# A change to a kernel

A Trainium2 kernel in raw Bass for eight cores. Each change is traced through the code before it is run; then its result is given, and at the end why.

## The inputs

From the reference program:

~~~python
D_MODEL = 2048
BATCH = 1
SEQ = 8192
DEPTH = 2
MEM_LEN = 256
N_MIXERS = 2
D_FF = 5632
CHUNK = 128
GMLP_WIDTH = 2048
GMLP_GROUPS = 8
GMLP_GROUP_DIM = GMLP_WIDTH // GMLP_GROUPS
CONV_WIDTH = 3
XATTN_HEADS = 4
XATTN_HEAD_DIM = D_MODEL // XATTN_HEADS
RMS_EPS = 1e-6
LN_EPS = 1e-5
kernel_name = "hybrid_gmlp_shortconv_macaron_memxattn"
def setup_inputs(seed: int = 0) -> dict:
    key = jax.random.key(seed)
    ks = iter(jax.random.split(key, 32))
    n_a = (DEPTH + 1) // 2
    n_b = DEPTH // 2
    D, F, E = D_MODEL, D_FF, GMLP_WIDTH
    def w(shape, fan_in):
        return jax.random.normal(next(ks), shape, jnp.float32) * (fan_in ** -0.5)
    def gain(shape):
        return 1.0 + 0.02 * jax.random.normal(next(ks), shape, jnp.float32)
    def bias(shape):
        return 0.02 * jax.random.normal(next(ks), shape, jnp.float32)
    return {
        "x": jax.random.normal(next(ks), (BATCH, SEQ, D), jnp.float32),
        "mem": jax.random.normal(next(ks), (BATCH, MEM_LEN, D), jnp.float32),
        "ffn1_norm": gain((DEPTH, D)),
        "ffn1_w13": w((DEPTH, D, 2 * F), D),
        "ffn1_w2": w((DEPTH, F, D), F),
        "mix_norm": gain((DEPTH, D)),
        "gmlp_w_in": w((n_a, D, 2 * E), D),
        "gmlp_ln_g": gain((n_a, E)),
        "gmlp_ln_b": bias((n_a, E)),
        "gmlp_w_s": w((n_a, GMLP_GROUPS, CHUNK, CHUNK), CHUNK),
        "gmlp_b_s": gain((n_a, GMLP_GROUPS, CHUNK)),
        "gmlp_w_out": w((n_a, E, D), E),
        "conv_w_in": w((n_b, D, 3 * D), D),
        "conv_w": w((n_b, CONV_WIDTH, D), CONV_WIDTH),
        "conv_w_out": w((n_b, D, D), D),
        "xattn_norm": gain((DEPTH, D)),
        "mem_norm": gain((DEPTH, D)),
        "xattn_wq": w((DEPTH, D, D), D),
        "xattn_wkv": w((DEPTH, D, 2 * D), D),
        "xattn_wo": w((DEPTH, D, D), D),
        "ffn2_norm": gain((DEPTH, D)),
        "ffn2_w13": w((DEPTH, D, 2 * F), D),
        "ffn2_w2": w((DEPTH, F, D), F),
        "final_norm": gain((D,)),
    }
~~~

## The kernel

This version passes the check below. Parts that the changes do not touch are left out, as marked.

~~~python
import contextlib
import numpy as np
import concourse.bass as bass
import concourse.mybir as mybir
from concourse.bass_utils import run_bass_kernel_spmd
F32 = mybir.dt.float32
BF16 = mybir.dt.bfloat16
AF = mybir.ActivationFunctionType
ALU = mybir.AluOpType
AX = mybir.AxisListType
D = 2048
KC = 16
HCH = 44
MEM = 256
NCORES = 8
TOWN = 1024
NT = 1026
BL = [(0, 384), (384, 384), (768, 258)]
NB = 3
CHW = [128 * i for i in range(8)] + [NT - 128]
NG, GS = 4, 11
AUX = 22592
SLOTB = 8224
SLOTE = SLOTB // 2
NSLOT = 8
POOLB = AUX + NSLOT * SLOTB
TW = 384
NTS = 5
class Tok:
    __slots__ = ("sem", "val")
    def __init__(self, sem, val):
        self.sem, self.val = sem, val
class Eng:
    def __init__(self, name, sem):
        self.name, self.sem, self.cnt, self.ops, self.seen = name, sem, 0, [], {}
    def wait(self, toks, skip_own=False):
        best = {}
        for t in toks:
            if t is None or (skip_own and t.sem is self.sem):
                continue
            k = id(t.sem)
            if self.seen.get(k, 0) >= t.val:
                continue
            if k not in best or best[k].val < t.val:
                best[k] = t
        for k, t in best.items():
            self.seen[k] = t.val
            self.ops.append(("wait", t.sem, t.val))
    def emit(self, fn, signal=False):
        if signal:
            self.cnt += 1
            self.ops.append(("sig", fn))
            return Tok(self.sem, self.cnt)
        self.ops.append(("op", fn))
        return None
    def replay(self, e):
        for op in self.ops:
            if op[0] == "wait":
                e.wait_ge(op[1], op[2])
            elif op[0] == "op":
                op[1](e)
            elif op[0] == "sig":
                op[1](e).then_inc(self.sem, 1)
            elif op[0] == "dma":
                e.dma_start(out=op[1], in_=op[2]).then_inc(op[3], 16)
class Tracker:
    def __init__(self):
        self.w, self.r, self.birth, self.keys, self.live = {}, {}, {}, {}, []
        self.nreg = 0
    def alloc(self, off, nbytes):
        rid = self.nreg
        self.nreg += 1
        toks, keep = {}, []
        for (o, n, old) in self.live:
            if o < off + nbytes and off < o + n:
                cand = list(self.birth[old])
                for k in self.keys[old]:
                    cand.append(self.w.get(k))
                    cand.extend(self.r.get(k, {}).values())
                for t in cand:
                    if t is not None and (id(t.sem) not in toks or toks[id(t.sem)].val < t.val):
                        toks[id(t.sem)] = t
                if off <= o and o + n <= off + nbytes:
                    continue
            keep.append((o, n, old))
        self.live = keep + [(off, nbytes, rid)]
        self.birth[rid] = list(toks.values())
        self.keys[rid] = set()
        return rid
    def _born(self, k):
        if k[0] in self.keys:
            self.keys[k[0]].add(k)
            return self.birth[k[0]]
        return []
    def deps_read(self, keys):
        out = []
        for k in keys:
            b = self._born(k)
            if k in self.w:
                out.append(self.w[k])
            else:
                out.extend(b)
        return out
    def deps_write(self, keys):
        out = []
        for k in keys:
            b = self._born(k)
            if k in self.w:
                out.append(self.w[k])
            else:
                out.extend(b)
            out.extend(self.r.get(k, {}).values())
        return out
    def did_read(self, keys, tok):
        for k in keys:
            d = self.r.setdefault(k, {})
            cur = d.get(id(tok.sem))
            if cur is None or cur.val < tok.val:
                d[id(tok.sem)] = tok
    def did_write(self, keys, tok):
        for k in keys:
            self.w[k] = tok
            self.r[k] = {}
def build():
    nc = bass.Bass("TRN2", target_bir_lowering=False)
    es = contextlib.ExitStack()
    def din(name, shape):
        return nc.dram_tensor(name, list(shape), F32, kind="ExternalInput").ap()
# ... lines 129 to 151 left out
    out_d = [nc.dram_tensor(f"out_{b}", [128, KC * n], F32, kind="ExternalOutput").ap().rearrange("p (c t) -> p c t", c=KC)
             for b, (_, n) in enumerate(BL)]
    mdr = [nc.dram_tensor(f"mdr_{l}", [4, 128, 4096], BF16, kind="Internal").ap() for l in range(2)]
    vdr = [nc.dram_tensor(f"vdr_{l}", [4, 128, 4096], BF16, kind="Internal").ap() for l in range(2)]
    def sb(name, shape, dt):
        return es.enter_context(nc.sbuf_tensor(name, list(shape), dt))
    X = [sb(f"x{b}_sb", [128, KC, n], F32) for b, (_, n) in enumerate(BL)]
    H = sb("h_sb", [128, KC, NT], BF16)
    P = sb("pool_sb", [128, POOLB // 2], BF16)
    R = sb("r_sb", [128, NT], F32)
    ACC = sb("acc_sb", [128, NT], F32)
    SQ = sb("sq_sb", [128, 2, TW], F32)
    T = sb("t_sb", [128, NTS, TW], F32)
    KT = sb("kt_sb", [128, 4, MEM], BF16)
# ... lines 166 to 168 left out
    gains = sb("gains_sb", [128, 11, 16], F32)
    lngb = sb("lngb_sb", [128, 2, 16], F32)
    cw = sb("cw_sb", [128, 16, 3], F32)
    st = sb("st_sb", [128, 256], F32)
    eps = sb("eps_sb", [128, 2], F32)
    ps = [es.enter_context(nc.psum_tensor(f"ps{i}", [128, 512], F32)) for i in range(8)]
    def pv(off, dt, shape):
        n = int(np.prod(shape))
        size = 2 if dt is BF16 else 4
        assert off % size == 0 and off + n * size <= POOLB
        if dt is BF16:
            ap = P[:, off // 2: off // 2 + n]
        else:
            ap = P[:, off // 2: off // 2 + 2 * n].bitcast(F32)
        if len(shape) == 2:
            ap = ap.rearrange("p (a b) -> p a b", a=shape[0])
        elif len(shape) == 3:
            ap = ap.rearrange("p (a b c) -> p a b c", a=shape[0], b=shape[1])
        return ap
    def sem(name):
        return es.enter_context(nc.semaphore(name))
    PE = Eng("pe", sem("s_pe"))
    ACT = Eng("act", sem("s_act"))
    DVE = Eng("dve", sem("s_dve"))
    POOL = Eng("pool", sem("s_pool"))
    SP = Eng("sp", sem("s_sp"))
    TR = Tracker()
    sem_cnt = {}
    def job(eng, fns, reads=(), writes=()):
        reads, writes = list(reads), list(writes)
        eng.wait(TR.deps_read(reads) + TR.deps_write(writes), skip_own=(eng is PE))
        for fn in fns[:-1]:
            eng.emit(fn)
        tok = eng.emit(fns[-1], signal=True)
        TR.did_read(reads, tok)
        TR.did_write(writes, tok)
        return tok
    def dma(q, out_ap, in_ap, semh, reads=(), writes=()):
        reads, writes = list(reads), list(writes)
        q.wait(TR.deps_read(reads) + TR.deps_write(writes))
        sem_cnt[id(semh)] = sem_cnt.get(id(semh), 0) + 16
        q.ops.append(("dma", out_ap, in_ap, semh))
        tok = Tok(semh, sem_cnt[id(semh)])
        TR.did_read(reads, tok)
        TR.did_write(writes, tok)
        return tok
# ... lines 215 to 217 left out
    def set_ring(order):
        ring["order"], ring["pos"] = list(order), 0
    def slot_off(s):
        return AUX + s * SLOTB if s < NSLOT else (s - NSLOT) * SLOTB
    def next_slot():
        s = ring["order"][ring["pos"] % len(ring["order"])]
        ring["pos"] += 1
        return s
    def load(src, nel, cols):
        s = next_slot()
        rid = TR.alloc(slot_off(s), nel * 2)
        nb = nel // 2048 if nel % 2048 == 0 else 2
        dst = pv(slot_off(s), BF16, [nel])
        dma(POOL, dst.rearrange("p (a b) -> p a b", a=nb), src.rearrange("p (a b) -> p a b", a=nb),
            slot_sems[s], writes=[(rid,)])
        return (rid,), dst.rearrange("p (a b) -> p a b", b=cols)
    bank_next = [0]
    def bank():
        b = bank_next[0]
        bank_next[0] = (b + 1) % 8
        return b
    sq_next = [0]
    t_next = [0]
    def sq_slot():
        s = sq_next[0]
        sq_next[0] = (s + 1) % 2
        return s
    def t_slot():
        s = t_next[0]
        t_next[0] = (s + 1) % NTS
        return s
    def mm(o, l, r, start, stop):
        return lambda e: e.matmul(o, l, r, start=start, stop=stop)
    def pe_task(mms, reads, banks):
        return job(PE, [mm(*m) for m in mms], reads=reads, writes=[("ps", b) for b in banks])
    def act_fn(out, in_, func, **kw):
        return lambda e: e.activation(out=out, in_=in_, func=func, **kw)
    def tt(out, in0, in1, op):
        return lambda e: e.tensor_tensor(out=out, in0=in0, in1=in1, op=op)
    def stt(out, in0, scalar, in1, op0, op1):
        return lambda e: e.scalar_tensor_tensor(out=out, in0=in0, scalar=scalar, in1=in1, op0=op0, op1=op1)
    def ts(out, in0, s1, s2, op0, op1=None):
        if op1 is None:
            return lambda e: e.tensor_scalar(out=out, in0=in0, scalar1=s1, scalar2=None, op0=op0)
        return lambda e: e.tensor_scalar(out=out, in0=in0, scalar1=s1, scalar2=s2, op0=op0, op1=op1)
    def cp(out, in_):
        return lambda e: e.tensor_copy(out=out, in_=in_)
    x_tok = {}
    g_sem = sem("s_gains")
    dma(SP, gains[:, :, :].rearrange("p a b -> p (a b)"), gains_d, g_sem, writes=[("gains",)])
    for b, (t0, n) in enumerate(BL):
        for k in range(4):
            xs = sem(f"s_x{b}_{k}")
# ... lines 271 to 279 left out
    def flush_pend():
        while pend:
            pend.pop(0)()
    def square_add(src, skey, acc, akey, n, first):
        if first:
            job(ACT, [act_fn(acc, src, AF.Square)], reads=[skey], writes=[akey])
            return
        s = sq_slot()
        job(ACT, [act_fn(SQ[:, s, :n], src, AF.Square)], reads=[skey], writes=[("sq", s)])
        pend.append(lambda: job(DVE, [tt(acc, acc, SQ[:, s, :n], ALU.add)],
                                reads=[("sq", s), akey], writes=[akey]))
    def post(d, b, gi, on=None):
        t0, n = BL[b]
        xs = X[b][:, d, :]
        if gi is not None:
            h, g = H[:, d, t0:t0 + n], gains[:, gi, d:d + 1]
            fn = ts(h, xs, g, None, ALU.mult) if on is DVE else act_fn(h, xs, AF.Copy, scale=g)
            job(on or ACT, [fn], reads=[("x", d, b), ("gains",)], writes=[("h", d, b)])
        flush_pend()
        square_add(xs, ("x", d, b), ACC[:, t0:t0 + n], ("acc", b), n, d == 0)
    def split(acc, akey, n):
        s = t_slot()
        v = T[:, s, :].bitcast(BF16)
        hi, lo = v[:, 0:n], v[:, TW:TW + n]
        job(DVE, [cp(hi, acc)], reads=[akey], writes=[("t", s)])
        job(DVE, [tt(lo, acc, hi, ALU.subtract)], reads=[akey, ("t", s)], writes=[("t", s)])
        return ("t", s), hi, lo
    def inv_rms(out, okey, bk, n):
        job(ACT, [act_fn(out, ps[bk][:, :n], AF.Sqrt, bias=eps[:, 0:1], scale=1.0)],
            reads=[("ps", bk), ("eps",)], writes=[okey])
        job(DVE, [lambda e: e.reciprocal(out=out, in_=out)], reads=[okey], writes=[okey])
    RT = st[:, 0:9]
    def split_sums(blocks):
        flush_pend()
        return [(b, split(ACC[:, BL[b][0]:BL[b][0] + BL[b][1]], ("acc", b), BL[b][1])) for b in blocks]
    def wide_stats(parts):
        made = []
        for b, (k, hi, lo) in parts:
            bk, n = bank(), BL[b][1]
            pe_task([(ps[bk][:, :n], onesD[:, :], hi, True, False), (ps[bk][:, :n], onesD[:, :], lo, False, True)],
                    [("onesD",), k], [bk])
            made.append((b, bk, n))
        for b, bk, n in made:
            inv_rms(R[:, BL[b][0]:BL[b][0] + n], ("r", b), bk, n)
    def token_stats(parts):
        bk = bank()
        mms = []
        for ch, w in enumerate(CHW):
            b = min(ch // 3, 2)
            _, hi, lo = parts[b][1]
            o = w - BL[b][0]
            mms.append((ps[bk][:, ch:ch + 1], hi[:, o:o + 128], onesD[:, 0:1], True, False))
            mms.append((ps[bk][:, ch:ch + 1], lo[:, o:o + 128], onesD[:, 0:1], False, True))
        pe_task(mms, [("onesD",)] + [k for _, (k, _, _) in parts], [bk])
        inv_rms(RT, ("rt",), bk, 9)
    def stats(blocks):
        wide_stats(split_sums(blocks))
    def add_to_x(d, b, bk, scale):
        t0, n = BL[b]
        xs = X[b][:, d, :]
        if scale == 1.0:
            fn = tt(xs, ps[bk][:, :n], xs, ALU.add)
        else:
            fn = stt(xs, ps[bk][:, :n], scale, xs, ALU.mult, ALU.add)
        job(DVE, [fn], reads=[("ps", bk), ("x", d, b)], writes=[("x", d, b)])
    def hkeys(b):
        return [("h", kc, b) for kc in range(KC)]
    def proj(W, wk, c0, b, first=True):
        t0, n = BL[b]
        bk = bank()
        pe_task([(ps[bk][:, :n], W[:, kc, c0:c0 + 128], H[:, kc, t0:t0 + n], kc == 0, kc == KC - 1)
                 for kc in range(KC)], [wk] + hkeys(b), [bk])
        return bk
    def times_r(b, bk, rr=None, rkey="r"):
        t0, n = BL[b]
        s = t_slot()
        rr = R if rr is None else rr
        job(DVE, [tt(T[:, s, :n], ps[bk][:, :n], rr[:, t0:t0 + n], ALU.mult)],
            reads=[("ps", bk), (rkey, b)], writes=[("t", s)])
        return s
    def out_proj(w_d, gfn, gkeys, nxt, order):
        set_ring(order)
        for q in range(8):
            wk, W = load(w_d[q], 4096, 256)
            for dd in range(2):
                d = 2 * q + dd
                for b, (t0, n) in enumerate(BL):
                    bk = bank()
                    pe_task([(ps[bk][:, :n], W[:, kc, dd * 128:(dd + 1) * 128], gfn(kc, b), kc == 0, kc == KC - 1)
                             for kc in range(KC)], [wk] + gkeys(b), [bk])
                    add_to_x(d, b, bk, 1.0)
                    post(d, b, nxt)
    def memory_side(l, gmi, s_mn, s_st):
        parts = []
        for i in range(2):
            s = next_slot()
            rid = TR.alloc(slot_off(s), 8192)
            v = pv(slot_off(s), F32, [8, MEM])
            dma(SP, v, memT_d[:, 8 * i:8 * i + 8, :], hslot_sems[s], writes=[(rid,)])
            parts.append(((rid,), v))
        src = [(parts[c // 8][0], parts[c // 8][1][:, c % 8, :]) for c in range(KC)]
        sc = TR.alloc(slot_off(s_st), 4096)
        SC = pv(slot_off(s_st), F32, [4, MEM])
        acc, rr = SC[:, 0, :], SC[:, 1, :]
        hi, lo = (pv(slot_off(s_st) + 2048 + 512 * i, BF16, [MEM]) for i in range(2))
        flush_pend()
        for c in range(KC):
            square_add(src[c][1], src[c][0], acc, (sc, 0), MEM, c == 0)
            flush_pend()
        job(DVE, [cp(hi, acc)], reads=[(sc, 0)], writes=[(sc, 2)])
        job(DVE, [tt(lo, acc, hi, ALU.subtract)], reads=[(sc, 0), (sc, 2)], writes=[(sc, 3)])
        yield
        bk = bank()
        pe_task([(ps[bk][:, :MEM], onesD[:, :], hi, True, False), (ps[bk][:, :MEM], onesD[:, :], lo, False, True)],
# ... lines 394 to 396 left out
        MN = pv(slot_off(s_mn), BF16, [KC, MEM])
# ... lines 398 to 401 left out
        for h in range(4):
            for side in range(2):
# ... lines 404 to 414 left out
                for dh in range(2):
                    wk, W = load((wq_d, wo_d)[side][l][2 * h + dh], 4096, 1024)
                    if side == 0:
                        M = pv(slot_off(s_st), BF16, [KC, MEM])
                        for d2 in range(4):
# ... lines 420 to 422 left out
                            c = dh * 8 + 2 * d2
                            job(ACT, [act_fn(M[:, c:c + 2, :], ps[bk][:, :].rearrange("p (a b) -> p a b", a=2), AF.Copy,
                                             scale=512.0 ** -0.5)], reads=[("ps", bk)], writes=[(stg, dh, d2)])
                    else:
                        M = pv(slot_off(s_st), BF16, [2, D])
                        for d2 in range(4):
                            mc, nb = d2 // 2, d2 % 2
                            bk = bank()
                            pe_task([(ps[bk][:, :], KT[:, jc, mc * 128:(mc + 1) * 128], W[:, jc, nb * 512:(nb + 1) * 512],
                                      jc == 0, jc == 3) for jc in range(4)], [wk] + kk, [bk])
                            c = dh * 1024 + nb * 512
                            job(ACT, [act_fn(M[:, mc, c:c + 512], ps[bk][:, :], AF.Copy)],
                                reads=[("ps", bk)], writes=[(stg, dh, d2)])
                    yield
                dst = (mdr, vdr)[side][l][h]
                dma(SP, dst.rearrange("p (a b) -> p a b", a=2),
                    pv(slot_off(s_st), BF16, [2, 2048]), st_sem,
                    reads=[(stg, dh, d2) for dh in range(2) for d2 in range(4)], writes=[("dr", l, side, h)])
    def ffn(l, f, nxt, first=False, side=None, last=False):
        hid = TR.alloc(0, GS * NT * 2)
        HID = pv(0, BF16, [GS, NT])
        def unit(jl, W, wk, b):
            t0, n = BL[b]
            gb = proj(W, wk, 0, b)
            ub = proj(W, wk, 128, b)
            return gb, ub
        def finish(jl, b, gb, ub):
            t0, n = BL[b]
            s = times_r(b, gb)
            job(ACT, [act_fn(T[:, s, :n], T[:, s, :n], AF.Silu)], reads=[("t", s)], writes=[("t", s)])
            u = times_r(b, ub)
            job(DVE, [tt(HID[:, jl, t0:t0 + n], T[:, s, :n], T[:, u, :n], ALU.mult)],
                reads=[("t", s), ("t", u)], writes=[(hid, jl, b)])
        for g in range(NG):
            j0 = 0
            if g == 0:
                wk, W = load(w13_d[(l, f)][0], 4096, 256)
                if first:
                    POOL.wait([x_tok[(1, 2)]])
                for b in range(NB):
                    if first:
                        for d in range(KC):
                            post(d, b, 0, on=DVE if d % 2 else ACT)
                        gb, ub = unit(0, W, wk, b)
                        stats([b])
                        finish(0, b, gb, ub)
                if not first:
                    parts = split_sums([0, 1, 2])
                    held = [unit(0, W, wk, 0)]
                    wide_stats(parts)
                    for b in range(NB):
                        if b + 1 < NB:
                            held.append(unit(0, W, wk, b + 1))
                        finish(0, b, *held[b])
                j0 = 1
            for jl in range(j0, GS):
                wk, W = load(w13_d[(l, f)][g * GS + jl], 4096, 256)
                gbs = [proj(W, wk, 0, b) for b in range(NB)]
                sl = []
                for b, (t0, n) in enumerate(BL):
                    s = times_r(b, gbs[b])
                    job(ACT, [act_fn(T[:, s, :n], T[:, s, :n], AF.Silu)], reads=[("t", s)], writes=[("t", s)])
                    sl.append(s)
                for b, (t0, n) in enumerate(BL):
                    ub = proj(W, wk, 128, b)
                    u = times_r(b, ub)
                    job(DVE, [tt(HID[:, jl, t0:t0 + n], T[:, sl[b], :n], T[:, u, :n], ALU.mult)],
                        reads=[("t", sl[b]), ("t", u)], writes=[(hid, jl, b)])
                if side is not None and not (g == 0 and jl < 3):
                    next(side, None)
            lastg = g == NG - 1
            def down(W2, wk, dd, d, b):
                t0, n = BL[b]
                bk = bank()
                pe_task([(ps[bk][:, :n], W2[:, hc, dd * 128:(dd + 1) * 128], HID[:, hc, t0:t0 + n], hc == 0, hc == GS - 1)
                         for hc in range(GS)], [wk] + [(hid, hc, b) for hc in range(GS)], [bk])
                add_to_x(d, b, bk, 0.5)
            if lastg and last:
                ws = [load(w2_d[(l, f)][g * 8 + q], GS * 256, 256) for q in range(8)]
                todo = []
                for b in range(NB):
                    for d in range(KC):
                        wk, W2 = ws[d // 2]
                        down(W2, wk, d % 2, d, b)
                        post(d, b, None)
                        job(ACT, [act_fn(X[b][:, d, :], X[b][:, d, :], AF.Copy, scale=gains[:, 10, d:d + 1])],
                            reads=[("x", d, b), ("gains",)], writes=[("x", d, b)])
                        if d == 1 and b > 0:
                            stats([b - 1])
                            todo = final_steps(b - 1)
                        elif d > 1 and todo:
                            todo.pop(0)()
                stats([NB - 1])
                for fn in final_steps(NB - 1):
                    fn()
# ... lines 518 to 529 left out
    def final_steps(b):
        t0, n = BL[b]
        def step(k):
            cs = slice(4 * k, 4 * k + 4)
            xk = [("x", c, b) for c in range(4 * k, 4 * k + 4)]
            job(DVE, [tt(X[b][:, cs, :], X[b][:, cs, :], R[:, t0:t0 + n].unsqueeze(1).to_broadcast([128, 4, n]), ALU.mult)],
                reads=xk + [("r", b)], writes=xk)
            dma(SP, out_d[b][:, cs, :], X[b][:, cs, :], o_sem, reads=xk)
        return [(lambda k=k: step(k)) for k in range(4)]
    def gmlp(nxt):
        CHB = [min(ch // 3, 2) for ch in range(9)]
        vr = TR.alloc(0, 16 * 1152 * 2)
        V = pv(0, BF16, [16, 1152])
        so = slot_off(2)
        cr = TR.alloc(so, 8192)
        C = pv(so, F32, [16, 128])
# ... lines 546 to 553 left out
        dma(SP, TrF, trilT_d, sems[2], writes=[(wr, 2)])
        dma(SP, TrFt, trilTt_d, sems[3], writes=[(wr, 3)])
# ... lines 556 to 559 left out
        S = st[:, 16:160].rearrange("p (c k q) -> p c k q", c=9, k=2)
        mom = st[:, 160:178].rearrange("p (c k) -> p c k", c=9)
        nv, vv, rstd, nmr = (st[:, 178 + 9 * i:187 + 9 * i] for i in range(4))
        def evac_v(q, ch, bk):
            v = V[:, 2 * q:2 * q + 2, ch * 128:(ch + 1) * 128]
            vk = [(vr, 2 * q, ch), (vr, 2 * q + 1, ch)]
            job(ACT, [act_fn(v, ps[bk][:, :256].rearrange("p (a b) -> p a b", a=2), AF.Gelu,
                             scale=RT[:, ch:ch + 1], accum_out=S[:, ch, 0, q:q + 1])],
                reads=[("ps", bk), ("rt",)], writes=vk + [("s", ch, 0, q)])
            s_ = sq_slot()
            job(ACT, [act_fn(SQ[:, s_, :256].rearrange("p (a b) -> p a b", a=2), v, AF.Square,
                             accum_out=S[:, ch, 1, q:q + 1])], reads=vk, writes=[("sq", s_), ("s", ch, 1, q)])
        def layer_norm():
# ... lines 573 to 576 left out
            job(DVE, [tt(nv, nv, mom[:, :, 1], ALU.subtract)], reads=[("mom",), ("nv",)], writes=[("nv",)])
            job(ACT, [act_fn(vv, nv, AF.Sqrt, bias=eps[:, 1:2], scale=-1.0)],
                reads=[("nv",), ("eps",)], writes=[("vv",)])
            job(DVE, [lambda e: e.reciprocal(out=rstd, in_=vv)], reads=[("vv",)], writes=[("rstd",)])
            job(DVE, [stt(nmr, mom[:, :, 0], -1.0, rstd, ALU.mult, ALU.mult)],
                reads=[("mom",), ("rstd",)], writes=[("nmr",)])
            for ch in range(9):
                v = V[:, :, ch * 128:(ch + 1) * 128]
                vk = [(vr, fc, ch) for fc in range(KC)]
                job(DVE, [ts(v, v, rstd[:, ch:ch + 1], nmr[:, ch:ch + 1], ALU.mult, ALU.add)],
                    reads=vk + [("rstd",), ("nmr",)], writes=vk)
        parts = split_sums([0, 1, 2])
        for q in range(8):
            wk, W = load(gv_d[q], 4096, 256)
            held = []
            for ch, w in enumerate(CHW):
                bk = bank()
                pe_task([(ps[bk][:, :256], H[:, kc, w:w + 128], W[:, kc, :], kc == 0, kc == KC - 1) for kc in range(KC)],
                        [wk] + hkeys(CHB[ch]), [bk])
                held.append((ch, bk))
                if q == 0 and ch < 3:
                    if ch < 2:
                        continue
                    token_stats(parts)
                for a in held:
                    evac_v(q, *a)
                held = []
            if q == 0:
                wide_stats(parts)
            if q == 1:
                job(DVE, [tt(WsT[:, g, :], WsF[:, g, :], TrF, ALU.mult) for g in range(8)],
                    reads=[(wr, 0), (wr, 2)], writes=[(wr, 4)])
                job(DVE, [tt(WsTt[:, g, :], WsFt[:, g, :], TrFt, ALU.mult) for g in range(8)],
                    reads=[(wr, 1), (wr, 3)], writes=[(wr, 5)])
            if q == 2:
# ... lines 612 to 622 left out
        def project_u(fc):
            if fc % 2 == 0:
                made["w"] = load(gu_d[fc // 2], 4096, 256)
            wk, W = made["w"]
            made[fc] = [proj(W, wk, (fc % 2) * 128, b) for b in range(NB)]
        project_u(0)
        project_u(1)
        for fc in range(KC):
# ... lines 631 to 638 left out
            for b, (t0, n) in enumerate(BL):
# ... lines 640 to 642 left out
                mms = [(ps[bk][:, i * 128:(i + 1) * 128], V[:, fc, ch * 128:(ch + 1) * 128], WsT[:, g, :], True, True)
                       for i, ch in enumerate(chs)]
                if b == 2:
                    mms.append((ps[bk][:, 256:258], V[:, fc, 1024:1152], WsTt[:, g, :], True, True))
                    chs = chs + [8]
                pe_task(mms, [(wr, 4), (wr, 5)] + [(vr, fc, ch) for ch in chs], [bk])
                s = t_slot()
                m = nch * 128
                fns = [stt(T[:, s, :m].rearrange("p (a b) -> p a b", b=128),
                           ps[bk][:, :m].rearrange("p (a b) -> p a b", b=128), lngb[:, 0, fc:fc + 1],
                           C[:, fc, :].unsqueeze(1).to_broadcast([128, nch, 128]), ALU.mult, ALU.add)]
                if b == 2:
                    fns.append(stt(T[:, s, 256:258], ps[bk][:, 256:258], lngb[:, 0, fc:fc + 1], C[:, fc, 0:2],
                                   ALU.mult, ALU.add))
                job(DVE, fns, reads=[("ps", bk), ("lngb",), (cr, fc)], writes=[("t", s)])
                job(DVE, [tt(V[:, fc, t0:t0 + n], T[:, s, :n], T[:, us[b], :n], ALU.mult)],
                    reads=[("t", s), ("t", us[b])], writes=[(vr, fc, ch) for ch in chs])
        out_proj(go_d, lambda kc, b: V[:, kc, BL[b][0]:BL[b][0] + BL[b][1]],
                 lambda b: [(vr, fc, ch) for fc in range(KC) for ch in ([6, 7, 8] if b == 2 else range(3 * b, 3 * b + 3))],
                 nxt, [4, 5, 6, 7, 2, 3, 2, 3])
    def xattn(l, nxt):
        mk, vk = [], []
        for h in range(4):
            rid = TR.alloc(slot_off(4 + h), 8192)
            dma(SP, pv(slot_off(4 + h), BF16, [2, 2048]), mdr[l][h].rearrange("p (a b) -> p a b", a=2),
                hslot_sems[4 + h], reads=[("dr", l, 0, h)], writes=[(rid,)])
            mk.append((rid,))
        for h in range(4):
            rid = TR.alloc(slot_off(h), 8192)
            dma(SP, pv(slot_off(h), BF16, [2, 2048]), vdr[l][h].rearrange("p (a b) -> p a b", a=2),
                hslot_sems[h], reads=[("dr", l, 1, h)], writes=[(rid,)])
            vk.append((rid,))
        M = pv(slot_off(4), BF16, [4 * SLOTE]).rearrange("p (h k) -> p h k", h=4)[:, :, 0:4096] \
            .rearrange("p h (c m) -> p h c m", c=KC)
        VW = [pv(slot_off(h), BF16, [2, D]) for h in range(4)]
        pt = TR.alloc(0, 8 * NT * 2)
        PT = pv(0, BF16, [8, NT])
        pb = [TR.alloc(8 * NT * 2 + 2048 * i, 2048) for i in range(2)]
        PB = [pv(8 * NT * 2 + 2048 * i, BF16, [1024]) for i in range(2)]
        sm = st[:, 16:48].rearrange("p (i k h) -> p i k h", i=2, k=4)
        def scores(ch):
            w, b = CHW[ch], min(ch // 3, 2)
            bk = [bank(), bank()]
            pe_task([(ps[bk[i]][:, :].rearrange("p (a b) -> p a b", a=2), H[:, kc, w:w + 128], M[:, 2 * i:2 * i + 2, kc, :],
                      kc == 0, kc == KC - 1) for kc in range(KC) for i in range(2)], mk + hkeys(b), bk)
            return bk
        def softmax(ch, bk):
            z = ch % 2
            mx, nb, su, rs = (sm[:, z, k, :] for k in range(4))
            for i in range(2):
                job(DVE, [lambda e, i=i: e.tensor_reduce(out=mx[:, 2 * i:2 * i + 2],
                                                         in_=ps[bk[i]][:, :].rearrange("p (a b) -> p a b", a=2),
                                                         axis=AX.X, op=ALU.max)],
                    reads=[("ps", bk[i])], writes=[("mx", z, i)])
            job(DVE, [ts(nb, mx, RT[:, ch:ch + 1], -1.0, ALU.mult, ALU.mult)],
                reads=[("mx", z, 0), ("mx", z, 1), ("rt",)], writes=[("nb", z)])
            for h in range(4):
                job(ACT, [act_fn(PB[z][:, h * 256:(h + 1) * 256], ps[bk[h // 2]][:, (h % 2) * 256:(h % 2 + 1) * 256],
                                 AF.Exp, scale=RT[:, ch:ch + 1], bias=nb[:, h:h + 1], accum_out=su[:, h:h + 1])],
                    reads=[("ps", bk[h // 2]), ("rt",), ("nb", z)], writes=[(pb[z], h), ("su", z, h)])
            job(DVE, [lambda e: e.reciprocal(out=rs, in_=su)], reads=[("su", z, h) for h in range(4)], writes=[("rs", z)])
            job(DVE, [ts(PB[z][:, h * 256:(h + 1) * 256], PB[z][:, h * 256:(h + 1) * 256], rs[:, h:h + 1], None, ALU.mult)
                      for h in range(4)], reads=[("rs", z)] + [(pb[z], h) for h in range(4)],
                writes=[(pb[z], h) for h in range(4)])
        def turn(ch):
            z, bk = ch % 2, bank()
            pst = ps[bk][:, :].bitcast(BF16)
            job(PE, [(lambda e, k=k: e.transpose(pst[:, k * 128:(k + 1) * 128], PB[z][:, k * 128:(k + 1) * 128], ident[:, :]))
                     for k in range(8)], reads=[("ident",)] + [(pb[z], h) for h in range(4)], writes=[("ps", bk)])
            src = pst.rearrange("p (k t) -> p k t", k=8)
            if ch < 8:
                job(DVE, [cp(PT[:, :, ch * 128:(ch + 1) * 128], src)], reads=[("ps", bk)], writes=[(pt, ch)])
            else:
                job(DVE, [cp(PT[:, :, 1024:1026], src[:, :, 126:128])], reads=[("ps", bk)], writes=[(pt, ch)])
        parts = split_sums([0, 1, 2])
        for ch in range(9):
            bk = scores(ch)
            if ch == 0:
                token_stats(parts)
            softmax(ch, bk)
            if ch > 0:
                turn(ch - 1)
        for b, (t0, n) in enumerate(BL):
            chs = [6, 7, 8] if b == 2 else list(range(3 * b, 3 * b + 3))
            for d in range(KC):
                bk = bank()
                pe_task([(ps[bk][:, :n], VW[k // 2][:, k % 2, d * 128:(d + 1) * 128], PT[:, k, t0:t0 + n], k == 0, k == 7)
                         for k in range(8)], vk + [(pt, ch) for ch in chs], [bk])
                add_to_x(d, b, bk, 1.0)
                post(d, b, nxt)
                if b == 0 and d == 3:
                    turn(8)
    def conv(nxt):
        zr = [TR.alloc(4112 * i, 4112) for i in range(2)]
        Z = [pv(4112 * i, F32, [1028]) for i in range(2)]
        ar = [TR.alloc(8224 + 4104 * i, 4104) for i in range(2)]
        A = [pv(8224 + 4104 * i, F32, [NT]) for i in range(2)]
        gr = TR.alloc(slot_off(0), KC * NT * 2)
        G = pv(slot_off(0), BF16, [KC, NT])
        for i in range(2):
            job(DVE, [lambda e, i=i: e.memset(Z[i][:, 0:2], 0.0)], writes=[(zr[i], "pad")])
        Wb = None
        for fc in range(KC):
            z = fc % 2
            wk, W = load(ccv_d[fc], 4096, 256)
            if fc % 2 == 0:
                wbk, Wb = load(cb_d[fc // 2], 4096, 256)
            parts = split_sums([0, 1, 2]) if fc == 0 else None
            def pair(b):
                return proj(W, wk, 0, b), proj(W, wk, 128, b)
            held = [pair(0)]
            if fc == 0:
                wide_stats(parts)
            for b, (t0, n) in enumerate(BL):
                if b + 1 < NB:
                    held.append(pair(b + 1))
                if fc == 0:
                    job(DVE, [tt(ACC[:, t0:t0 + n], R[:, t0:t0 + n], R[:, t0:t0 + n], ALU.mult)],
                        reads=[("r", b)], writes=[("acc", b)])
                c_, v_ = held[b]
                s = times_r(b, c_, ACC, "acc")
                job(DVE, [tt(Z[z][:, 2 + t0:2 + t0 + n], ps[v_][:, :n], T[:, s, :n], ALU.mult)],
                    reads=[("ps", v_), ("t", s)], writes=[(zr[z], b)])
            zk = [(zr[z], b) for b in range(NB)] + [(zr[z], "pad")]
            job(ACT, [act_fn(A[z], Z[z][:, 2:2 + NT], AF.Copy, scale=cw[:, fc, 2:3])], reads=zk + [("cw",)],
                writes=[(ar[z],)])
            for i in (1, 0):
                job(DVE, [stt(A[z], Z[z][:, i:i + NT], cw[:, fc, i:i + 1], A[z], ALU.mult, ALU.add)],
                    reads=zk + [("cw",), (ar[z],)], writes=[(ar[z],)])
            for b, (t0, n) in enumerate(BL):
                b_ = proj(Wb, wbk, (fc % 2) * 128, b)
                s = times_r(b, b_)
                job(DVE, [tt(G[:, fc, t0:t0 + n], T[:, s, :n], A[z][:, t0:t0 + n], ALU.mult)],
                    reads=[("t", s), (ar[z],)], writes=[(gr, fc, b)])
        out_proj(co_d, lambda kc, b: G[:, kc, BL[b][0]:BL[b][0] + BL[b][1]],
                 lambda b: [(gr, fc, b) for fc in range(KC)], nxt, [4, 5, 6, 7, 8, 9, 8, 9])
    set_ring([0, 1, 2, 3, 4, 5])
    ffn(0, 0, 1, first=True, side=memory_side(0, 3, 6, 7))
    dma(POOL, ident[:, :], ident_d, c_sem[2], writes=[("ident",)])
    set_ring([4, 5, 6, 7])
    gmlp(2)
    xattn(0, 4)
    set_ring([4, 5, 6, 7, 0, 1, 2, 3])
    ffn(0, 1, 5)
    set_ring([0, 1, 2, 3, 4, 5])
# ... lines 788 to 791 left out
    set_ring([4, 5, 6, 7, 0, 1, 2, 3])
    ffn(1, 1, None, last=True)
    SP.ops.append(("wait", o_sem, sem_cnt[id(o_sem)]))
    with nc.Block() as block:
        @block.tensor
        def _(e):
            PE.replay(e)
        @block.scalar
        def _(e):
            ACT.replay(e)
        @block.vector
        def _(e):
            DVE.replay(e)
        @block.gpsimd
        def _(e):
            POOL.replay(e)
        @block.sync
        def _(e):
            SP.replay(e)
    es.close()
    return nc
def _pieces(W, ncols):
    K, C = W.shape
    npc = C // ncols
    return np.ascontiguousarray(W.reshape(K // 128, 128, npc, ncols).transpose(2, 1, 0, 3)).reshape(npc, 128, (K // 128) * ncols)
# ... lines 817 to 850 left out
    gb = np.stack([f(inputs["gmlp_ln_g"])[0], f(inputs["gmlp_ln_b"])[0]], 0)
# ... lines 852 to 871 left out
        xs = np.zeros((NT, D), np.float32)
# ... lines 873 to 876 left out
        for b, (t0, n) in enumerate(BL):
# ... lines 878 to 880 left out
_NC_CACHE = {}
def kernel(**inputs):
    in_maps = _prep(inputs)
    if "nc" not in _NC_CACHE:
        _NC_CACHE["nc"] = build()
    nc = _NC_CACHE["nc"]
    res = run_bass_kernel_spmd(nc, in_maps, core_ids=list(range(NCORES)))
    outs = []
    for r in res.results:
        parts = [np.asarray(r[f"out_{b}"]).reshape(128, KC, n).transpose(2, 1, 0).reshape(n, D) for b, (_, n) in enumerate(BL)]
        outs.append(np.concatenate(parts, axis=0))
    outs = [outs[0]] + [o[2:] for o in outs[1:]]
    return np.concatenate(outs, axis=0)[:NCORES * TOWN].reshape(1, NCORES * TOWN, D).astype(np.float32)
~~~

## The check

Each version is built for the chip and then run in the instruction-level simulator with its race detector on. The run must end, and the outputs must be finite and agree with the reference within bounds. A version can fail by a data race, a semaphore race, a deadlock, NaN or inf, wrong values, a read of memory that it has not written, or a refusal by the build. The simulator fills memory that was never written with NaN and refuses most reads of bytes that still belong to an earlier tile.

## Change 1, to the kernel above

~~~diff
--- before.py
+++ after.py
@@ -248,8 +248,17 @@
         return s
     def mm(o, l, r, start, stop):
         return lambda e: e.matmul(o, l, r, start=start, stop=stop)
-    def pe_task(mms, reads, banks):
-        return job(PE, [mm(*m) for m in mms], reads=reads, writes=[("ps", b) for b in banks])
+    def pe_task(mms, reads, banks, per=None):
+        if per is None:
+            return job(PE, [mm(*m) for m in mms], reads=reads, writes=[("ps", b) for b in banks])
+        writes = [("ps", b) for b in banks]
+        PE.wait(TR.deps_read(reads) + TR.deps_write(writes), skip_own=True)
+        for i, m in enumerate(mms):
+            PE.wait(TR.deps_read(per[i]), skip_own=True)
+            tok = PE.emit(mm(*m), signal=i == len(mms) - 1)
+        TR.did_read(list(reads) + [k for ks in per for k in ks], tok)
+        TR.did_write(writes, tok)
+        return tok
     def act_fn(out, in_, func, **kw):
         return lambda e: e.activation(out=out, in_=in_, func=func, **kw)
     def tt(out, in0, in1, op):
@@ -296,6 +305,8 @@
             fn = ts(h, xs, g, None, ALU.mult) if on is DVE else act_fn(h, xs, AF.Copy, scale=g)
             job(on or ACT, [fn], reads=[("x", d, b), ("gains",)], writes=[("h", d, b)])
         flush_pend()
+        if d == KC - 1 and b > 0:
+            split_block(b - 1)
         square_add(xs, ("x", d, b), ACC[:, t0:t0 + n], ("acc", b), n, d == 0)
     def split(acc, akey, n):
         s = t_slot()
@@ -309,9 +320,15 @@
             reads=[("ps", bk), ("eps",)], writes=[okey])
         job(DVE, [lambda e: e.reciprocal(out=out, in_=out)], reads=[okey], writes=[okey])
     RT = st[:, 0:9]
+    done = {}
+    def split_block(b):
+        if b not in done:
+            done[b] = split(ACC[:, BL[b][0]:BL[b][0] + BL[b][1]], ("acc", b), BL[b][1])
     def split_sums(blocks):
         flush_pend()
-        return [(b, split(ACC[:, BL[b][0]:BL[b][0] + BL[b][1]], ("acc", b), BL[b][1])) for b in blocks]
+        for b in blocks:
+            split_block(b)
+        return [(b, done.pop(b)) for b in blocks]
     def wide_stats(parts):
         made = []
         for b, (k, hi, lo) in parts:
@@ -342,13 +359,11 @@
         else:
             fn = stt(xs, ps[bk][:, :n], scale, xs, ALU.mult, ALU.add)
         job(DVE, [fn], reads=[("ps", bk), ("x", d, b)], writes=[("x", d, b)])
-    def hkeys(b):
-        return [("h", kc, b) for kc in range(KC)]
     def proj(W, wk, c0, b, first=True):
         t0, n = BL[b]
         bk = bank()
         pe_task([(ps[bk][:, :n], W[:, kc, c0:c0 + 128], H[:, kc, t0:t0 + n], kc == 0, kc == KC - 1)
-                 for kc in range(KC)], [wk] + hkeys(b), [bk])
+                 for kc in range(KC)], [wk], [bk], per=[[("h", kc, b)] for kc in range(KC)])
         return bk
     def times_r(b, bk, rr=None, rkey="r"):
         t0, n = BL[b]
@@ -366,11 +381,12 @@
                 for b, (t0, n) in enumerate(BL):
                     bk = bank()
                     pe_task([(ps[bk][:, :n], W[:, kc, dd * 128:(dd + 1) * 128], gfn(kc, b), kc == 0, kc == KC - 1)
-                             for kc in range(KC)], [wk] + gkeys(b), [bk])
+                             for kc in range(KC)], [wk], [bk], per=[gkeys(kc, b) for kc in range(KC)])
                     add_to_x(d, b, bk, 1.0)
                     post(d, b, nxt)
     def memory_side(l, gmi, s_mn, s_st):
         parts = []
+        SP.wait([Tok(PE.sem, PE.cnt)])
         for i in range(2):
             s = next_slot()
             rid = TR.alloc(slot_off(s), 8192)
@@ -438,6 +454,37 @@
                 dma(SP, dst.rearrange("p (a b) -> p a b", a=2),
                     pv(slot_off(s_st), BF16, [2, 2048]), st_sem,
                     reads=[(stg, dh, d2) for dh in range(2) for d2 in range(4)], writes=[("dr", l, side, h)])
+    def first_steps():
+        offs = [slot_off(6), slot_off(7), slot_off(5)]
+        rid = [TR.alloc(o, 4 * TW * 4) for o in offs]
+        for b, (t0, n) in enumerate(BL):
+            A4, Q0, Q1 = (pv(o, F32, [4, n]) for o in offs)
+            late = []
+            for k in range(4):
+                cs = range(4 * k, 4 * k + 4)
+                for d in cs:
+                    h, xs, g = H[:, d, t0:t0 + n], X[b][:, d, :], gains[:, 0, d:d + 1]
+                    if d % 2 == 0:
+                        job(DVE, [ts(h, xs, g, None, ALU.mult)], reads=[("x", d, b), ("gains",)], writes=[("h", d, b)])
+                    else:
+                        job(ACT, [act_fn(h, xs, AF.Copy, scale=g)], reads=[("x", d, b), ("gains",)], writes=[("h", d, b)])
+                q = k % 2
+                o, ok = (A4, (rid[0],)) if k == 0 else ((Q0, Q1)[q], (rid[1 + q],))
+                for fn in late:
+                    fn()
+                late = []
+                job(ACT, [act_fn(o, X[b][:, 4 * k:4 * k + 4, :], AF.Square)], reads=[("x", d, b) for d in cs], writes=[ok])
+                if k > 0:
+                    late.append(lambda o=o, ok=ok: job(DVE, [tt(A4, A4, o, ALU.add)], reads=[ok, (rid[0],)],
+                                                       writes=[(rid[0],)]))
+                if k == 1:
+                    yield None
+            for fn in late:
+                fn()
+            job(DVE, [tt(A4[:, 0:2, :], A4[:, 0:2, :], A4[:, 2:4, :], ALU.add)], reads=[(rid[0],)], writes=[(rid[0],)])
+            job(DVE, [tt(ACC[:, t0:t0 + n], A4[:, 0, :], A4[:, 1, :], ALU.add)], reads=[(rid[0],)], writes=[("acc", b)])
+            yield b
+        yield None
     def ffn(l, f, nxt, first=False, side=None, last=False):
         hid = TR.alloc(0, GS * NT * 2)
         HID = pv(0, BF16, [GS, NT])
@@ -457,15 +504,16 @@
             j0 = 0
             if g == 0:
                 wk, W = load(w13_d[(l, f)][0], 4096, 256)
+                todo = []
                 if first:
-                    POOL.wait([x_tok[(1, 2)]])
-                for b in range(NB):
-                    if first:
-                        for d in range(KC):
-                            post(d, b, 0, on=DVE if d % 2 else ACT)
-                        gb, ub = unit(0, W, wk, b)
-                        stats([b])
-                        finish(0, b, gb, ub)
+                    for step in first_steps():
+                        if step is not None:
+                            held = unit(0, W, wk, step)
+                            stats([step])
+                            todo.append((step, held))
+                        elif todo:
+                            b, held = todo.pop()
+                            finish(0, b, *held)
                 if not first:
                     parts = split_sums([0, 1, 2])
                     held = [unit(0, W, wk, 0)]
@@ -476,6 +524,8 @@
                         finish(0, b, *held[b])
                 j0 = 1
             for jl in range(j0, GS):
+                if first and g == 0 and jl < 3:
+                    POOL.wait([x_tok[((1, 0), (2, 3))[jl - 1]]])
                 wk, W = load(w13_d[(l, f)][g * GS + jl], 4096, 256)
                 gbs = [proj(W, wk, 0, b) for b in range(NB)]
                 sl = []
@@ -495,7 +545,7 @@
                 t0, n = BL[b]
                 bk = bank()
                 pe_task([(ps[bk][:, :n], W2[:, hc, dd * 128:(dd + 1) * 128], HID[:, hc, t0:t0 + n], hc == 0, hc == GS - 1)
-                         for hc in range(GS)], [wk] + [(hid, hc, b) for hc in range(GS)], [bk])
+                         for hc in range(GS)], [wk], [bk], per=[[(hid, hc, b)] for hc in range(GS)])
                 add_to_x(d, b, bk, 0.5)
             if lastg and last:
                 ws = [load(w2_d[(l, f)][g * 8 + q], GS * 256, 256) for q in range(8)]
@@ -592,7 +642,7 @@
             for ch, w in enumerate(CHW):
                 bk = bank()
                 pe_task([(ps[bk][:, :256], H[:, kc, w:w + 128], W[:, kc, :], kc == 0, kc == KC - 1) for kc in range(KC)],
-                        [wk] + hkeys(CHB[ch]), [bk])
+                        [wk], [bk], per=[[("h", kc, CHB[ch])] for kc in range(KC)])
                 held.append((ch, bk))
                 if q == 0 and ch < 3:
                     if ch < 2:
@@ -658,7 +708,7 @@
                 job(DVE, [tt(V[:, fc, t0:t0 + n], T[:, s, :n], T[:, us[b], :n], ALU.mult)],
                     reads=[("t", s), ("t", us[b])], writes=[(vr, fc, ch) for ch in chs])
         out_proj(go_d, lambda kc, b: V[:, kc, BL[b][0]:BL[b][0] + BL[b][1]],
-                 lambda b: [(vr, fc, ch) for fc in range(KC) for ch in ([6, 7, 8] if b == 2 else range(3 * b, 3 * b + 3))],
+                 lambda kc, b: [(vr, kc, ch) for ch in range(3 * b, 3 * b + 3)],
                  nxt, [4, 5, 6, 7, 2, 3, 2, 3])
     def xattn(l, nxt):
         mk, vk = [], []
@@ -677,17 +727,18 @@
         VW = [pv(slot_off(h), BF16, [2, D]) for h in range(4)]
         pt = TR.alloc(0, 8 * NT * 2)
         PT = pv(0, BF16, [8, NT])
-        pb = [TR.alloc(8 * NT * 2 + 2048 * i, 2048) for i in range(2)]
-        PB = [pv(8 * NT * 2 + 2048 * i, BF16, [1024]) for i in range(2)]
-        sm = st[:, 16:48].rearrange("p (i k h) -> p i k h", i=2, k=4)
+        pb = [TR.alloc(8 * NT * 2 + 2048 * i, 2048) for i in range(3)]
+        PB = [pv(8 * NT * 2 + 2048 * i, BF16, [1024]) for i in range(3)]
+        sm = st[:, 16:64].rearrange("p (i k h) -> p i k h", i=3, k=4)
         def scores(ch):
             w, b = CHW[ch], min(ch // 3, 2)
             bk = [bank(), bank()]
             pe_task([(ps[bk[i]][:, :].rearrange("p (a b) -> p a b", a=2), H[:, kc, w:w + 128], M[:, 2 * i:2 * i + 2, kc, :],
-                      kc == 0, kc == KC - 1) for kc in range(KC) for i in range(2)], mk + hkeys(b), bk)
+                      kc == 0, kc == KC - 1) for kc in range(KC) for i in range(2)], mk, bk,
+                    per=[[("h", kc, b)] for kc in range(KC) for i in range(2)])
             return bk
         def softmax(ch, bk):
-            z = ch % 2
+            z = ch % 3
             mx, nb, su, rs = (sm[:, z, k, :] for k in range(4))
             for i in range(2):
                 job(DVE, [lambda e, i=i: e.tensor_reduce(out=mx[:, 2 * i:2 * i + 2],
@@ -705,7 +756,7 @@
                       for h in range(4)], reads=[("rs", z)] + [(pb[z], h) for h in range(4)],
                 writes=[(pb[z], h) for h in range(4)])
         def turn(ch):
-            z, bk = ch % 2, bank()
+            z, bk = ch % 3, bank()
             pst = ps[bk][:, :].bitcast(BF16)
             job(PE, [(lambda e, k=k: e.transpose(pst[:, k * 128:(k + 1) * 128], PB[z][:, k * 128:(k + 1) * 128], ident[:, :]))
                      for k in range(8)], reads=[("ident",)] + [(pb[z], h) for h in range(4)], writes=[("ps", bk)])
@@ -720,8 +771,8 @@
             if ch == 0:
                 token_stats(parts)
             softmax(ch, bk)
-            if ch > 0:
-                turn(ch - 1)
+            if ch > 1:
+                turn(ch - 2)
         for b, (t0, n) in enumerate(BL):
             chs = [6, 7, 8] if b == 2 else list(range(3 * b, 3 * b + 3))
             for d in range(KC):
@@ -730,8 +781,8 @@
                          for k in range(8)], vk + [(pt, ch) for ch in chs], [bk])
                 add_to_x(d, b, bk, 1.0)
                 post(d, b, nxt)
-                if b == 0 and d == 3:
-                    turn(8)
+                if b == 0 and d in (1, 3):
+                    turn(7 + d // 2)
     def conv(nxt):
         zr = [TR.alloc(4112 * i, 4112) for i in range(2)]
         Z = [pv(4112 * i, F32, [1028]) for i in range(2)]
@@ -775,7 +826,7 @@
                 job(DVE, [tt(G[:, fc, t0:t0 + n], T[:, s, :n], A[z][:, t0:t0 + n], ALU.mult)],
                     reads=[("t", s), (ar[z],)], writes=[(gr, fc, b)])
         out_proj(co_d, lambda kc, b: G[:, kc, BL[b][0]:BL[b][0] + BL[b][1]],
-                 lambda b: [(gr, fc, b) for fc in range(KC)], nxt, [4, 5, 6, 7, 8, 9, 8, 9])
+                 lambda kc, b: [(gr, kc, b)], nxt, [4, 5, 6, 7, 8, 9, 8, 9])
     set_ring([0, 1, 2, 3, 4, 5])
     ffn(0, 0, 1, first=True, side=memory_side(0, 3, 6, 7))
     dma(POOL, ident[:, :], ident_d, c_sem[2], writes=[("ident",)])
~~~

### Trace

**Step 1. Hunks in order.**
- `pe_task` gains `per`: key waits before each matmul, one signal on the last.
- `post` calls `split_block(b - 1)` at d=15, b>0, before `square_add`. A `done` dict holds splits, and `split_sums` pops them (ACC, T slots).
- `hkeys` goes. `proj`, `out_proj`, `down`, the gmlp v loop and `scores` use per-kc keys.
- `memory_side` begins with an SP wait on the current PE count.
- New `first_steps` uses pool slots 6, 7 and 5 for squares and writes H and ACC. The first block of `ffn` is driven by it.
- The POOL wait moves from `x_tok[(1,2)]` to `(1,0)` at jl=1 and `(2,3)` at jl=2.
- xattn: three PB buffers, `st[:,16:64]`, turns lagging by two, turns 7 and 8 at d=1 and d=3.
- Both `gkeys` lambdas take `(kc, b)`.

**Step 2. `pe_task` bookkeeping.** Does a matmul read before its writer has signalled? For `proj`, matmul kc is preceded by `PE.wait(TR.deps_read(per[i]))` on `("h", kc, b)`. Trips kc=0, 7 and 15 each use exactly `H[:, kc, t0:t0+n]`. The bank's old readers are waited for before matmul 0 by `deps_write(writes)`. The token from i=len-1 is recorded as reader of all keys. MATMULs complete in program order by the Trainium skill's TensorE page, so the last signal covers the earlier reads. No other job is recorded between the waits, so the tracker state is stable. `seen` only drops waits already issued on the PE queue.

**Step 3. Key lists against bytes.** `scores` has 32 matmuls, kc outer and i inner, and `per` is built with the same nesting. Chunk 8 starts at 898 and ends at 1026, inside block 2, and `min(8//3,2)`=2. In gmlp's out_proj, `range(3*b, 3*b+3)` gives 0-2, 3-5, 6-8. Block 2 columns 768..1025 lie in chunks 6, 7 and 8, which is the old set, and kc picks V's row. Conv reads `G[:, kc, ...]` under `(gr, kc, b)`, the key its writer uses. `down` reads HID under `(hid, hc, b)`, likewise. Both out_proj callers pass the two-argument form. No printed call of `hkeys` remains.

**Step 4. Early split: is ACC complete?** In out_proj at d=15, b=1, the pending add of (15,0) is run by `flush_pend()` first; then `split_block(0)` reads ACC block 0, which has all 16 terms. At b=2 the same holds for block 1. Block 2 is split in `split_sums`, after its own flush. In xattn b is outer, so block 0 was complete long before (15,1). The ordinary ffn down loop lies in the left-out lines, so its order is not visible.

**Step 5. Do held T slots survive?** Between `split_block(0)` and the PE reads, out_proj and xattn take no `t_slot`; the three splits take three consecutive slots of five. gmlp's `evac_v` takes SQ slots only, and `wide_stats(parts)` closes q=0. Conv calls `wide_stats` before its first `times_r`; ffn does so before `finish`. No slot is overwritten with its parts still to be read.

**Step 6. Stale entries in `done`.** The last ffn is the odd case. At b=1, d=1, `stats([0])` splits and pops block 0. At b=1, d=15, `split_block(0)` finds no entry and splits block 0 again. This is a redundant read of unchanged ACC into a tracked T slot. At b=2, d=1, `stats([1])` finds no entry for block 1, because only block 0 was re-added, and splits fresh data. At (15,2) block 1 is split again; `stats([2])` is then fresh. Left-over entries 0 and 1 have no later consumer. Elsewhere, each printed post phase is followed by one `split_sums([0, 1, 2])`.

**Step 7. `first_steps` by hand.** Three allocations of 6144 bytes fit slots of 8224. For b=0:
- k=0 writes A4 with squares of chunks 0-3.
- k=1 writes Q1 under `rid[2]`, queues an add, and yields None.
- k=2 emits that add first, then writes Q0 under `rid[1]` and queues its add.
- k=3 emits A4+=Q0, then writes Q1. Its write waits for the k=1 add, the reader of `(rid[2],)`.
- After the loop A4+=Q1 is emitted.

The halves are folded, then rows 0 and 1 are summed into ACC. That is all 16 chunks. DVE jobs do not skip their own semaphore, so each fold waits for the preceding one. At b=1, ACT's A4 write waits for the ACC job, recorded as reader of `(rid[0],)`. For b=2, [4,258] is fully written before use. The lambda binds `o` and `ok`, and A4 changes only after `late` is drained. Could the in-place halves overlap? Output rows 0:2 coincide exactly with in0, and in1 is rows 2:4. All operands are SBUF fp32.

**Step 8. The yield protocol.** Values are None, 0, None, 1, None, 2, None. The first None finds `todo` empty; the others finish 0, 1 and 2. Banks: unit0 0,1; stats 2; unit1 3,4; stats 5; unit2 6,7; stats 0. Bank 0's next write waits for finish(0)'s read, which was emitted earlier. R is written in `stats` before each finish. The removed `post` calls also wrote H: `first_steps` writes it for all d, even on DVE and odd on ACT.

**Step 9. Slots 5-7 afterwards.** The ring gives slot 0 to the first weight, then 1, 2, 3. The memory parts take 4 and 5 at jl=3. Slot 5's allocation of 8192 inherits the last tokens on `rid[2]`'s region. Slot 7's `sc` of 4096 inherits A... correction: slot 6 holds A4, slot 7 holds Q0, slot 5 holds Q1. `sc` inherits Q0's tokens, and the old region is kept because it is only partly covered. The allocation for slot 6's MN is in left-out lines of `memory_side`; nothing printed shows it missing.

**Step 10. Added waits: can one be circular?** `SP.wait([Tok(PE.sem, PE.cnt)])` runs at the generator's first `next`, so it names an already emitted signal. The DMAs feeding those PE jobs precede it on their queues. x tokens follow the sems `s_x{b}_{k}` with b<3 and k<4, and (1,0) and (2,3) are in range; the assignment itself is left out, but the loads precede ffn. Every wait points backward in emission order, so no cycle forms.

**Step 11. xattn.** PB 2 ends at 16416+6144=22560 bytes, below 22592, and PT ends at 16416. `st` 16:64 is 3·4·4=48 columns and misses RT at 0:9. It overlaps gmlp's S under other names. S was last read in layer_norm, whose printed chain leads through rstd, V, out_proj, X, H and the scores before any softmax write, so both engines' old accesses are ordered.
Softmax(3) reuses z=0 after turn(0), emitted at ch=2; softmax(8) reuses z=2 after turn(5), emitted at ch=7. The loop ends with turn(6). At b=0, d=1 gives turn(7) and d=3 gives `7 + 3//2`=8. Block 0 reads PT chunks 0-2 only; blocks 1 and 2 come later, so chunks 7 and 8 are written first.

**Step 12. Weighing.** No printed line leads to a fault. The riskiest new access is the early ACC split in `post`, closed by the preceding `flush_pend()` and by the `("acc", b)` key. Next is the squares scratch in slots 5-7, closed by `TR.alloc` in the later users. Remaining doubt lies in left-out lines of ffn and memory_side. The forecast is that the version passes.

Verdict before the run: it passes the check (chance of passing: 89 in 100).

### Result

The version passed the check. It also gave the right result on a Trainium2 chip.

## Why change 1 passed

A near version failed with a data race:

~~~text
RaceCondition: Single-core race (core 0)
WRITE(pool_sb) without proper synchronization with prior op READ(pool_sb) which is DVE instruction #11, but this WRITE is only synchronized with DVE instructions through #0.
Prior Instruction I-41629 : DVE TensorTensor out=[dt.float32@pool_sb_set+17984:[[22096, 128], [1, 1536]]] in=[dt.float32@pool_sb_set+17984:[[22096, 128], [1, 1536]], dt.float32@pool_sb_set+15928:[[22096, 128], [1, 1536]]] op=AluOpType.add  update:S[s_dve]++1
Current Instruction I-37814 : ACT Activation out=[dt.float32@pool_sb_set+15928:[[22096, 128], [1, 1536]]] in=[dt.float32@x0_sb_set+4608:[[6144, 128], [1, 1536]], 0, 1, 0] func=ActivationFunctionType.Square  update:S[s_act]++1
~~~

From that version to this one:

~~~diff
--- before.py
+++ after.py
@@ -470,5 +470,5 @@
                         job(ACT, [act_fn(h, xs, AF.Copy, scale=g)], reads=[("x", d, b), ("gains",)], writes=[("h", d, b)])
                 q = k % 2
-                o, ok = (A4, (rid[0], b)) if k == 0 else ((Q0, Q1)[q], (rid[1 + q], b, k))
+                o, ok = (A4, (rid[0],)) if k == 0 else ((Q0, Q1)[q], (rid[1 + q],))
                 for fn in late:
                     fn()
@@ -476,12 +476,12 @@
                 job(ACT, [act_fn(o, X[b][:, 4 * k:4 * k + 4, :], AF.Square)], reads=[("x", d, b) for d in cs], writes=[ok])
                 if k > 0:
-                    late.append(lambda o=o, ok=ok: job(DVE, [tt(A4, A4, o, ALU.add)], reads=[ok, (rid[0], b)],
-                                                       writes=[(rid[0], b)]))
+                    late.append(lambda o=o, ok=ok: job(DVE, [tt(A4, A4, o, ALU.add)], reads=[ok, (rid[0],)],
+                                                       writes=[(rid[0],)]))
                 if k == 1:
                     yield None
             for fn in late:
                 fn()
-            job(DVE, [tt(A4[:, 0:2, :], A4[:, 0:2, :], A4[:, 2:4, :], ALU.add)], reads=[(rid[0], b)], writes=[(rid[0], b)])
-            job(DVE, [tt(ACC[:, t0:t0 + n], A4[:, 0, :], A4[:, 1, :], ALU.add)], reads=[(rid[0], b)], writes=[("acc", b)])
+            job(DVE, [tt(A4[:, 0:2, :], A4[:, 0:2, :], A4[:, 2:4, :], ALU.add)], reads=[(rid[0],)], writes=[(rid[0],)])
+            job(DVE, [tt(ACC[:, t0:t0 + n], A4[:, 0, :], A4[:, 1, :], ALU.add)], reads=[(rid[0],)], writes=[("acc", b)])
             yield b
         yield None
~~~

The fragile place is the reuse of the three square buffers in `first_steps`. With `q = k % 2`, k=1 and k=3 both square into Q1. The k=3 ACT write must follow the DVE add that reads the k=1 squares.

The line that keeps this right is `o, ok = (A4, (rid[0],)) if k == 0 else ((Q0, Q1)[q], (rid[1 + q],))`. Both trips use the key `(rid[2],)`. The add is emitted at k=2 and recorded as its reader, so `deps_write` makes the k=3 square wait for it.

The near version used `(rid[1 + q], b, k)`. Keys for k=1 and k=3 then differ, and the tracker finds only the birth tokens.

Its message fits exactly. Slot 5 starts at 22592 + 5·8224 = 63712 bytes, fp32 element 15928. Slot 6 starts at element 17984, which is A4. The ACT source `x0_sb_set+4608` is chunk 12 of 384 columns, so block 0, k=3. The add of A4 and Q1 is the prior reader.

The key `(rid[0], b)` dropped the tracker's own wait for A4 between blocks: block 1's k=0 square against block 0's ACC add. By the printed code that pair was still ordered, through `stats([0])`: its DVE split waits for the ACC add, its matmuls wait for the split, and ACT's Sqrt, earlier in ACT's queue than the square, waits for the matmuls. The plain `(rid[0],)` makes the wait direct.

The rule is the code's: `Tracker` orders accesses by key, never by address, after `alloc`.

The trace in hindsight. The forecast was right. Step 7 decided it: the k=3 write "waits for the k=1 add, the reader of `(rid[2],)`", and block 1's A4 write waits for the ACC job. The near version's keys dropped both waits; its message shows the first, and the second reuse was still ordered through `stats`. Step 12 nevertheless ranked the early ACC split above this scratch and credited only `TR.alloc` for later users, not the shared keys inside the generator. 

Steps 4, 9, 10 and 11 leaned on left-out lines: the ordinary `ffn` down loop, slot 6's later allocation, the `x_tok` assignment and part of `layer_norm`. The passed check settles those doubts for the simulator, and the chip run gave the right result.

To carry over. When a change reuses scratch buffers under a key-based tracker, check that every later write to the same bytes uses the key under which the earlier read was recorded, or is ordered after that read by a new `alloc` or a chain of other waits; adding a loop index such as `b` or `k` to the key drops the tracker's own wait wherever the index differs between the read and the write.
